# A change to a kernel

A Trainium2 kernel in raw Bass. Each change is traced through the code before it is run; then its result is given, and at the end why.

## The inputs

From the reference program:

~~~python
D_MODEL = 2048
BATCH = 1
SEQ = 512
DEPTH = 1
DEC_BATCH = 8
DEC_SEQ = 1
PAST_LEN = 256
PAGE_SIZE = 128
H_ATT = 8
DK_ATT = 64
DV_ATT = 128
H_RNN = 8
DK_RNN = 128
DV_RNN = 128
D_ATT = H_ATT * DV_ATT
D_RNN = H_RNN * DV_RNN
D_MIX = D_ATT + D_RNN
QK_ATT_W = H_ATT * 2 * DK_ATT
RNN_K_W = H_RNN * DK_RNN
IN_WIDTHS = (QK_ATT_W, QK_ATT_W, D_ATT, RNN_K_W, RNN_K_W, D_RNN, D_RNN)
D_IN = QK_ATT_W * 2 + D_ATT + RNN_K_W * 2 + D_RNN * 2
D_FF = 5632
CONV_W = 3
D_PLE = 256
ROPE_THETA = 10000.0
EPS = 1e-6
Q_BLOCK = 128
RNN_CHUNK = 16
NEG_INF = -1e30
kernel_name = "hymba_diffattn_hgrn2_convffn_step"
~~~

The reference program's inputs, by name, type and shape:

~~~text
x_prompt: float32 [1, 512, 2048]
x_sample: float32 [8, 1, 2048]
p_prompt: float32 [1, 1, 512, 256]
p_sample: float32 [1, 8, 1, 256]
cache_k: float32 [1, 20, 128, 8, 128]
cache_v: float32 [1, 20, 128, 8, 128]
state_rnn: float32 [1, 8, 8, 128, 128]
state_ffn_conv: float32 [1, 8, 2, 5632]
page_table: int32 [8, 2]
norm_mix: float32 [1, 2048]
w_in: float32 [1, 2048, 7168]
q_norm: float32 [1, 64]
k_norm: float32 [1, 64]
lam_q1: float32 [1, 64]
lam_k1: float32 [1, 64]
lam_q2: float32 [1, 64]
lam_k2: float32 [1, 64]
att_out_norm: float32 [1, 128]
rnn_out_norm: float32 [1, 128]
lower_bounds: float32 [2, 1024]
w_out: float32 [1, 2048, 2048]
norm_ffn: float32 [1, 2048]
w_gate: float32 [1, 2048, 5632]
w_up: float32 [1, 2048, 5632]
conv_w: float32 [1, 3, 5632]
conv_b: float32 [1, 5632]
w_down: float32 [1, 5632, 2048]
norm_ple: float32 [1, 2048]
w_ple_gate: float32 [1, 2048, 2048]
w_ple_proj: float32 [1, 256, 2048]
~~~

## The kernel

This version passes the check below. Parts that the changes do not touch are left out, as marked.

~~~python
from contextlib import ExitStack
import numpy as np
import concourse.bass as bass
from concourse import mybir
F32 = mybir.dt.float32
F32R = mybir.dt.float32r
I32 = mybir.dt.int32
ALU = mybir.AluOpType
ACT = mybir.ActivationFunctionType
AX = mybir.AxisListType
P = 128
D = 2048
SEQ = 512
NS = 8
T = SEQ + NS
TH = T // 2
# ... lines 17 to 19 left out
HEADS = 8
DK = 64
PAGE = 128
PAGES = 2
NPG = NS * PAGES
PAST = PAGE * PAGES
# ... lines 26 to 32 left out
SUB = 32
# ... lines 34 to 40 left out
COL_GROUPS = 4
GROUP_ROWS = P // COL_GROUPS
GROUP_STEP = GROUP_ROWS + 2
SPREAD = COL_GROUPS * GROUP_STEP
# ... lines 45 to 56 left out
C_FFN = C_OUT + OUT_CHUNKS
C_PLE = C_FFN + GROUPS * GROUP_CHUNKS
# ... lines 59 to 65 stand in the diff
RECURRENCE = {
    0: ["att_out"], 1: ["ssq_a"], 3: ["i_nat"], 7: ["kh_nat"], 9: ["upd"], 11: ["intra"], 14: ["rnn"], 16: ["s_upd"], 18: ["s_rnn"], 19: ["s_rnn_turn"], 20: ["ssq_r"],
}
HALVES = 2 * HEAD_CHUNKS
ROTATE_AT = {8: "rot_q", 12: "rot_k"}
K_PAGES_AT = {True: {10: range(NPG)}, False: {6: range(0, 6), 8: range(6, 11), 10: range(11, NPG)}}
V_PAGES_AT = {18: range(0, 6), 20: range(6, 11), 22: range(11, NPG)}
# ... lines 73 to 98 left out
    def task(self, name, it=0):
        b, i = self.at[name]
        return b, it * self.per + (self.start[b] + i + 1)
# ... lines 102 to 125 left out
def constants():
# ... lines 127 to 134 left out
    half = DK // 2
    inv = (np.float32(1.0) / np.power(np.float32(10000.0), np.arange(half, dtype=np.float32) * np.float32(2.0 / DK))).astype(np.float32)
    pos = np.concatenate([np.arange(SEQ), np.full(NS, PAST)]).astype(np.float32)
    ang = (inv[p % half][:, None] * pos[None, :]).astype(np.float32)
    put("cos", np.cos(ang).astype(np.float32))
    put("sin", (np.where(p % DK < half, 1.0, -1.0)[:, None] * np.sin(ang)).astype(np.float32))
# ... lines 141 to 144 left out
    put("sum_groups", (p[:, None] % GROUP_ROWS == np.arange(NS)[None, :]).astype(np.float32))
    put("delta8", np.tile(np.eye(NS, dtype=np.float32).reshape(1, -1), (P, 1)))
    put("delta_p", (p[:, None] % GROUP_ROWS == np.arange(NS // 2)[None, :]).astype(np.float32))
    put("group_head", (p[:, None] == np.arange(COL_GROUPS)[None, :] * GROUP_ROWS).astype(np.float32))
    group, row = p // GROUP_ROWS, p % GROUP_ROWS
    put("pairs", ((row[:, None] // 2 == np.arange(NS)[None, :]) & (group[:, None] == np.arange(NS)[None, :] % COL_GROUPS)).astype(np.float32))
# ... lines 151 to 154 left out
def program(nc, a, o):
    ctx = ExitStack()
    early, heads, late = ExitStack(), ExitStack(), ExitStack()
    def sem(name):
        return ctx.enter_context(nc.semaphore(name))
# ... lines 160 to 165 stand in the diff
    act2 = sb("act2", [P, KT, 2, T], F32R)
    act_lo, act_hi = act2[:, :, 0, :], act2[:, :, 1, :]
# ... lines 168 to 175 left out
    def K(name):
        at, w = _K[name]
        return const[:, at:at + w] if at < NKEPT else tables[:, at - NKEPT:at - NKEPT + w]
# ... lines 179 to 182 left out
    ident = K("ident")
# ... lines 184 to 190 left out
    rows_a = sb("rows_a", [P, P], into=early)
    rows_b = sb("rows_b", [P, 2, P], into=early)
# ... lines 193 to 204 stand in the diff
    v_nat = hb("v_nat", [P, 5, P])
    coef = hb("coef", [P, 1])
    lb = hb("lb", [P, HEADS])
    oml = hb("oml", [P, HEADS])
    lbt = hb("lbt", [P, 3, HEADS])
# ... lines 210 to 215 left out
    q_rot, k_rot = z_q, z_k
# ... lines 217 to 221 left out
    v_pages = k_pages
    s_p = hb("s_p", [P, PAST + 1])
    s_stat = hb("s_stat", [P, 5])
    w_sum = hb("w_sum", [P, NPG])
# ... lines 226 to 266 left out
    xT = lt("xT", [P, KT, T])
# ... lines 268 to 275 left out
    ffg = sb("ffg", [P, T + 2], into=ffn_)
# ... lines 277 to 289 left out
    M = [ctx.enter_context(nc.psum_tensor(f"scratch{i}", [P, 2, 512], F32)) for i in range(2)]
# ... lines 291 to 295 left out
    full = [sem(f"scratch{i}_full") for i in range(2)]
    free = [sem(f"scratch{i}_free") for i in range(2)]
    S = {}
    def flag(name):
        if name not in S:
            S[name] = sem(name)
        return S[name]
# ... lines 303 to 312 left out
    def pair_columns(ap):
        rows = ap.rearrange("p (j x) -> p j x", x=GROUP_STEP)[:, :, 0:2 * NS]
        return rows.rearrange("p j (a w) -> p a j w", w=2 * COL_GROUPS)[:, :, :, 0:2]
    scratch = Scratch()
# ... lines 317 to 326 left out
        scratch.base = [0, 0]
# ... lines 328 to 356 left out
    def _(sp):
# ... lines 358 to 370 left out
        def setup():
            sp.dma_start(const[:, :], a["consts"][:, 0:NKEPT]).then_inc(flag("const_in"), 16)
            rows = [("norm_mix", 0, 16), ("norm_ffn", 16, 16), ("norm_ple", 32, 16)]
# ... lines 374 to 393 left out
            for n, name in enumerate(("lam_q1", "lam_k1", "lam_q2", "lam_k2")):
                sp.dma_start(lamv[:, n, :], a[name].to_broadcast([P, DK])).then_inc(flag("lam_in"), 16)
# ... lines 396 to 410 left out
        def step(plan, it, h, r, pages):
            attention = any("ssq_q" in x for x in plan)
            recurrence = any("ssq_r" in x for x in plan)
            for s in range(HALVES):
# ... lines 415 to 437 left out
                        sp.wait_ge(flag("mix_a_done"), h)
                if attention and s in K_PAGES_AT[r is None]:
# ... lines 440 to 447 stand in the diff
                if recurrence and s == 8:
                    if not attention:
                        sp.wait_ge(flag("mix_a_done"), HEADS)
                    sp.dma_start(s_state[:, :, :], a["state_rnn"][0, :, bass.ds(r, 1), :, :].rearrange("b h k v -> k (b h) v")).then_inc(flag("s_state_in"), 16)
        pages = []
        def visit(what, arg):
            if what == "early":
                setup()
                for n in range(NPG):
                    pages.append(sp.value_load(pages_sb[0:1, n:n + 1], min_val=0, max_val=a["cache_k"].shape[1] - 1))
            elif what == "heads":
                plan, h0, h1 = arg
                if h0 == 0:
                    step(plan, 0, 0, None, pages)
                elif h1 == HEADS:
                    with sp.Fori(h0, h1) as h:
                        step(plan, h - 1, h, h - 1, pages)
# ... lines 465 to 496 left out
            elif what == "ffn":
                def group(g):
# ... lines 499 to 505 left out
                    rows = a["state_ffn_conv"][0].rearrange("b w f -> (b w) f")
                    for i in range(GF):
                        j = (i % 2) * GROUP_ROWS
                        sp.dma_start(conv_in[j:j + 2 * NS, i // 2, :], rows[:, bass.ds(g * (GF * P) + i * P, P)]).then_inc(flag("conv_in"), 16)
# ... lines 510 to 538 left out
    def _(pe):
# ... lines 540 to 544 left out
        def task(name, it, waits=(), counts=(), reads=()):
            b, v = scratch.task(name, it)
            if not isinstance(v, int) or v >= 2:
                pe.wait_ge(free[b], v - 1)
            others = [scratch.at[x][1] for x in reads if scratch.at[x][0] != b]
            if others:
                last = [x for x in reads if scratch.at[x] == (1 - b, max(others))][0]
                pe.wait_ge(*read(last, it))
            for f, n in waits:
                pe.wait_ge(flag(f), n)
            for sem_, n in counts:
                pe.wait_ge(sem_, n)
            return b
        def turn(out, in_, n):
            if n <= 32:
                return pe.matmul(out, in_, ident[0:n, 0:n], start=True, stop=True)
            return pe.transpose(out, in_, ident[0:n, 0:n])
        def wide(name, it, waits, lhsT, rhs):
            wide_into(task(name, it, waits), lhsT, rhs)
        def wide_into(b, lhsT, rhs):
            for half in range(2):
                mm = pe.matmul(M[b][:, half, 0:TH], lhsT, rhs[:, half * TH:(half + 1) * TH], start=True, stop=True)
            mm.then_inc(full[b], 1)
        def small(name, it, h, r):
            n = None if h is None else h + 1
            m = None if r is None else r + 1
            if name == "ssq_q":
# ... lines 572 to 583 stand in the diff
                    src = z_v
                elif name == "k_nat":
                    b = task(name, it, [("k_rot_done", n)])
                    src = k_rot
# ... lines 588 to 590 left out
                for j in range(4):
                    turn(M[b][:, 0, j * P:(j + 1) * P], src[:, j * P:(j + 1) * P], P)
                if name == "i_nat":
                    for x, part_ in ((0, src), (1, r_k)):
                        for j in range(2):
                            mm = pe.matmul(M[b][j * GROUP_ROWS:j * GROUP_ROWS + NS // 2, 1, x * P:(x + 1) * P],
                                           part_[:, SEQ + j * (NS // 2):SEQ + (j + 1) * (NS // 2)], ident, start=True, stop=True)
                else:
                    mm = turn(M[b][0:NS, 1, 0:P], src[:, SEQ:T], P)
                mm.then_inc(full[b], 1)
            elif name.startswith("score"):
                i = int(name[-1])
                w = (i + 1) * P
                b = task(name, it, [("q_rot_done", n), ("k_rot_done", n)])
                for m_ in range(2):
                    rows = slice(m_ * DK, (m_ + 1) * DK)
# ... lines 607 to 618 stand in the diff
                for j in range(i + 1):
                    mm = turn(M[b][:, 0, j * P:(j + 1) * P], wgt[:, j * P:(j + 1) * P], P)
                mm.then_inc(full[b], 1)
            elif name == "s_prob":
                b = task(name, it, [("s_p_done", n), ("v_two_done", n)])
                for y in range(2):
                    turn(M[b][:, 0, y * SPREAD:y * SPREAD + P], s_p[:, y * P:(y + 1) * P], P)
                turn(M[b][:, 1, 0:P], v_two[:, 0:P], P).then_inc(full[b], 1)
            elif name == "s_out":
                b = task(name, it, [("w_pad_done", n), ("new_w_done", n), ("v_pages_in", h * (NPG * 16) + NPG * 16)])
                for y in range(NPG):
                    j = y % COL_GROUPS
                    if y < COL_GROUPS:
                        w, rows = flat(w_pad[:, y:y + GROUP_ROWS // NS, :]), GROUP_ROWS
                    else:
                        w, rows = w_pad[:, y, :], NS
                    pe.matmul(M[b][j * GROUP_ROWS:j * GROUP_ROWS + rows, 0, 0:P], w, v_pages[:, y, :],
                              start=y < COL_GROUPS, stop=y >= NPG - COL_GROUPS + 1)
                pe.matmul(M[b][0:NS, 0, 0:P], new_w[:, :], new_v[:, :], start=False, stop=True).then_inc(full[b], 1)
            elif name == "s_turn":
                b = task(name, it, [], (), ["s_out"])
                pe.matmul(M[b][:, 0, 0:NS], s_o[:, :], K("sum_groups"), start=True, stop=True).then_inc(full[b], 1)
# ... lines 641 to 653 left out
            elif name == "intra":
                b = task(name, it, [("exp_km", r * SUBS + SUBS), ("r_qm_done", m)])
                for j in range(BLOCKS_T):
                    for i in reversed(range(SUBS)):
                        t = slice(j * P + i * SUB, j * P + (i + 1) * SUB)
                        for k in range(i + 1):
                            rows = slice(k * SUB, (k + 1) * SUB)
# ... lines 661 to 675 left out
            elif name == "s_upd":
                b = task(name, it, [("s_iexp_done", m)], (), ["i_nat"])
                for j in range(2):
                    rows = slice(j * GROUP_ROWS, j * GROUP_ROWS + NS // 2)
# ... lines 680 to 732 left out
        def token_sums():
# ... lines 734 to 736 left out
            for t in range(4):
                for t0, t1 in ((t * P, min(t * P + P, TH)), (max(t * P, TH), t * P + P)):
                    if t0 < t1:
                        half = t0 // TH
# ... lines 741 to 781 left out
        def visit(what, arg):
            nonlocal sum_task
            if what == "early":
# ... lines 785 to 787 left out
                turn(M[b][:, 0, 0:NROWS_A], rows_a[0:NROWS_A, :], NROWS_A).then_inc(full[b], 1)
# ... lines 789 to 838 left out
            elif what == "ffn":
                def sum_out():
                    sum_of_squares(SUM_EARLY + KT)
                def group(g):
                    def ff_block(f, first):
# ... lines 844 to 856 left out
                        turn(M[b][0:10, 0, 0:P], ffg[:, SEQ:SEQ + 10], P).then_inc(full[b], 1)
# ... lines 858 to 871 left out
            elif what == "ple":
                def y_turn(x, m):
# ... lines 874 to 876 left out
                    turn(M[b][0:NS, 1, 0:P], y_t[:, x, SEQ:T], P).then_inc(full[b], 1)
# ... lines 878 to 897 left out
                    ple(m, 0, (1, m - 1))
                    ple(m, 1, (0, m))
# ... lines 900 to 907 stand in the diff
    def _(act):
        def split(c, c2, slot, n=KC):
# ... lines 910 to 912 left out
            act.activation(w_hi[:, slot, 0:n, :], w_raw[:, slot, 0:n, :], ACT.Copy).then_inc(w_hi_ready, 1)
        def take(name, it, waits=()):
# ... lines 915 to 919 left out
        def func(out, in_, f, **kw):
            return act.activation(out, in_, f, **kw)
        def small(name, it, h, r):
            n = None if h is None else h + 1
            m = None if r is None else r + 1
            if name in ("ssq_q", "ssq_k", "ssq_r"):
# ... lines 926 to 935 left out
                ln = func(two(rr[:, :]), m_wide(b), ACT.Ln, scale=1.0 / count, bias=K("eps"))
                ln.then_inc(free[b], 1)
# ... lines 938 to 947 stand in the diff
                if h > 0:
                    act.wait_ge(flag(f"{name}_out"), h * 32)
                act.activation(dst[:, 0:4, :], M[b][:, 0, :].rearrange("p (j d) -> p j d", j=4), ACT.Copy)
                act.activation(dst[0:NS, 4, :], M[b][0:NS, 1, 0:P], ACT.Copy).then_inc(free[b], 1)
# ... lines 952 to 956 left out
            elif name.startswith("score"):
# ... lines 958 to 960 left out
                for m_ in range(2):
                    e = func(score[:, m_, 0:w], score[:, m_, 0:w], ACT.Exp, scale=SCALE, bias=neg_max[:, m_:m_ + 1],
                             accum_out=row_sum[:, m_:m_ + 1])
                e.then_inc(flag("exp_done"), 1)
            elif name.startswith("late_score"):
# ... lines 966 to 968 left out
                func(score[:, 1, 0:w], score[:, 1, 0:w], ACT.Copy, scale=row_lam[:, 0:1]).then_inc(flag("second_done"), 1)
# ... lines 970 to 973 left out
            elif name in ("w0", "w1", "w2", "w3"):
                i = int(name[-1])
                b = take(name, it)
                func(wT[:, i * (i + 1) // 2:(i + 1) * (i + 2) // 2, :], M[b][:, 0, 0:(i + 1) * P].rearrange("p (j q) -> p j q", j=i + 1), ACT.Copy).then_inc(free[b], 1)
            elif name == "s_out":
                b = take(name, it)
                func(s_o[:, :], M[b][:, 0, 0:P], ACT.Copy).then_inc(free[b], 1)
            elif name == "s_turn":
                b = take(name, it)
                func(oT[:, SEQ:T], M[b][:, 0, 0:NS], ACT.Copy).then_inc(free[b], 1)
            elif name == "att_out":
                b = take(name, it)
                func(oT[:, 0:SEQ], M[b][:, 0, :], ACT.Copy).then_inc(free[b], 1)
# ... lines 987 to 990 left out
            elif name == "i_nat":
                b = take(name, it)
                func(i_nat[:, 0:4, :], M[b][:, 0, :].rearrange("p (j d) -> p j d", j=4), ACT.Copy).then_inc(flag("i_nat_done"), 1)
                func(i_nat[0:2 * GROUP_ROWS, 4, :], M[b][0:2 * GROUP_ROWS, 1, 0:P], ACT.Copy)
                func(ks_nat[:, :], M[b][0:2 * GROUP_ROWS, 1, P:2 * P], ACT.Copy).then_inc(free[b], 1)
            elif name == "kh_nat":
                b = take(name, it)
                func(kh_nat[:, :, :], M[b][:, 0, :].rearrange("p (j d) -> p j d", j=4), ACT.Copy).then_inc(free[b], 1)
            elif name == "rnn":
                b = take(name, it)
                func(r_o[:, 0:SEQ], M[b][:, 0, :], ACT.Copy).then_inc(free[b], 1)
            elif name == "s_rnn_turn":
                b = take(name, it)
                func(r_o[:, SEQ:T], M[b][:, 0, 0:NS], ACT.Copy).then_inc(free[b], 1)
# ... lines 1005 to 1012 left out
        def mixed(k, src):
            func(act_hi[:, k, :], src, ACT.Copy).then_inc(flag("act_hi_ready"), 1)
# ... lines 1015 to 1017 left out
        def step(plan, it, h, r):
            for s in range(HALVES):
# ... lines 1020 to 1040 left out
                if r is not None and s == 0:
# ... lines 1042 to 1050 left out
                    func(r_e[:, :], r_k[:, 0:SEQ], ACT.Ln, bias=K("tiny")).then_inc(flag("log_k"), 1)
                if r is not None and s == 1:
                    b = take("ssq_a", it)
                    func(two(rr[:, :]), m_wide(b), ACT.Ln, scale=1.0 / P, bias=K("eps")).then_inc(free[b], 1)
# ... lines 1055 to 1067 left out
                    act.wait_ge(*evacuated("q", h))
                    func(sq[:, :], z_q[:, :], ACT.Square).then_inc(flag("sq_q"), 1)
# ... lines 1070 to 1075 stand in the diff
                if r is not None and s == 13:
                    act.wait_ge(*read("upd", it))
# ... lines 1078 to 1088 left out
        def operand(k, src, gain):
            func(column(act_hi, k), src, ACT.Copy, scale=gain).then_inc(flag("act_hi_ready"), 1)
# ... lines 1091 to 1096 left out
        def norm(b, v):
            act.wait_ge(full[b], v)
            func(two(R[:, :]), m_wide(b), ACT.Ln, scale=1.0 / D, bias=K("eps")).then_inc(free[b], 1)
# ... lines 1100 to 1123 left out
        def visit(what, arg):
            nonlocal norm_task
            if what == "early":
# ... lines 1127 to 1129 left out
                func(xT0[:, :, SEQ:T], M[b][:, 0, 0:KT * NS].rearrange("p (y c) -> p y c", y=KT), ACT.Copy).then_inc(free[b], 1)
                for t in range(4):
# ... lines 1132 to 1134 left out
                    func(xT0[:, 0:8, t * P:(t + 1) * P], M[b][:, :, :].rearrange("p a (y c) -> p (a y) c", y=4), ACT.Copy).then_inc(free[b], 1)
# ... lines 1136 to 1146 left out
                func(two(R[:, :]), m_wide(b), ACT.Ln, scale=1.0 / D, bias=K("eps")).then_inc(free[b], 1)
# ... lines 1148 to 1153 left out
                func(lbt[:, 0:2, :], lbt[:, 0:2, :], ACT.Exp).then_inc(flag("setup_e"), 1)
# ... lines 1155 to 1163 left out
            elif what == "out":
# ... lines 1165 to 1174 left out
                func(pT[:, :, 0:SEQ], M[b][:, :, :], ACT.Copy).then_inc(free[b], 1)
                b = take("ps_turn", 0)
                func(pT[:, :, SEQ:T], M[b][:, 0, 0:2 * NS].rearrange("p (a c) -> p a c", a=2), ACT.Copy).then_inc(free[b], 1)
# ... lines 1178 to 1180 left out
                func(pT_hi[:, :, :], pT[:, :, :], ACT.Copy).then_inc(flag("pT_hi_done"), 1)
# ... lines 1182 to 1192 left out
            elif what == "ffn":
                def group(g, final=False):
                    def ff_block(f, first):
# ... lines 1196 to 1203 left out
                        if first:
                            b = take("c_old", g)
                            func(conv_old[:, :, :, :].rearrange("p (x a) b w -> p a x (b w)", a=2),
                                 M[b][:, :, 0:PAIRS_F * 16].rearrange("p a (x r) -> p a x r", r=16), ACT.Copy).then_inc(free[b], 1)
# ... lines 1208 to 1211 left out
                        func(column(u_hi, f), ffu[:, :], ACT.Copy).then_inc(flag("u_hi_done"), 1)
                        b = take("c_new", n)
                        act.wait_ge(flag("conv_out"), g * 32 + 16)
                        func(conv_new[:, bass.ds(f * P, P)], M[b][0:10, 0, 0:P], ACT.Copy).then_inc(free[b], 1)
# ... lines 1216 to 1236 left out
            elif what == "ple":
# ... lines 1238 to 1240 left out
                def y_out(x, m):
# ... lines 1242 to 1246 left out
                    func(y_nat[0:NS, x, 4, :], M[b][0:NS, 1, 0:P], ACT.Copy).then_inc(free[b], 1)
# ... lines 1248 to 1273 left out
    def _(dve):
# ... lines 1275 to 1278 left out
        def take(name, it, waits=()):
# ... lines 1280 to 1284 left out
        def scaled(g, z, n):
            dve.tensor_tensor(low_part[:, :], low_sums(G[g]), R[:, 0:TA], ALU.mult).then_inc(g_low[g], 1)
            dve.tensor_tensor(z, high_sums(G[g]), R[:, :], ALU.mult).then_inc(g_free[g], 1)
            dve.wait_ge(g_low[g], n)
            dve.wait_ge(g_free[g], n)
            dve.tensor_tensor(z[:, 0:TA], z[:, 0:TA], low_part[:, :], ALU.add).then_inc(g_sum[g], 1)
        def added(g, x, n):
            dve.tensor_tensor(x, high_sums(G[g]), x, ALU.add).then_inc(g_low[g], 1)
            dve.wait_ge(g_low[g], n)
            dve.tensor_tensor(x[:, 0:TA], low_sums(G[g]), x[:, 0:TA], ALU.add).then_inc(g_free[g], 1)
# ... lines 1295 to 1298 left out
        def small(name, it, h, r):
            n = None if h is None else h + 1
            m = None if r is None else r + 1
            if name in ("ssq_q", "ssq_k"):
                z, gain, i = (z_q, ROWS_A["q"], 1) if name == "ssq_q" else (z_k, ROWS_A["k"], 2)
                dve.wait_ge(flag("rr_q" if i == 1 else "rr_k"), n)
                dve.scalar_tensor_tensor(zn[:, :], z[:, :], vec(gain), rr[:, :], ALU.mult, ALU.mult).then_inc(flag("zn_done"), 1)
                dve.wait_ge(flag("zn_done"), h * 2 + i)
                dve.tensor_tensor(z[:, :], zn[:, :], K("cos"), ALU.mult).then_inc(flag("cos_done"), 1)
            elif name in ("rot_q", "rot_k"):
                z, dst, i, sig = (z_q, q_rot, 1, "q_rot_done") if name == "rot_q" else (z_k, k_rot, 2, "k_rot_done")
                half = DK // 2
                for j in range(0, P, half):
                    src, out = slice(j, j + half), slice(j ^ half, (j ^ half) + half)
                    t = dve.tensor_tensor(rot[out, :], zn[src, :], K("sin")[src, :], ALU.mult)
                t.then_inc(flag("sin_done"), 1)
                dve.wait_ge(flag("sin_done"), h * 2 + i)
# ... lines 1316 to 1328 stand in the diff
                    t = dve.tensor_copy(pair_columns(v_two[:, :])[:, :, :, m_:m_ + 1].rearrange("p a j o -> p a (j o)"),
                                        z_v[:, SEQ:T].rearrange("p (a j) -> p a j", j=COL_GROUPS))
                t.then_inc(flag("v_two_done"), 1)
            elif name.startswith("score"):
# ... lines 1333 to 1339 left out
                for m_ in range(2):
                    t = dve.tensor_tensor_reduce(score[:, m_, 0:w], M[b][:, m_, 0:w], K("causal")[:, SEQ - w:SEQ], 1.0, -3e38,
                                                 ALU.add, ALU.max, row_max[:, m_:m_ + 1])
                t.then_inc(free[b], 1)
                dve.wait_ge(free[b], scratch.task(name, it)[1])
                dve.tensor_scalar(neg_max[:, :], row_max[:, :], -SCALE, None, ALU.mult).then_inc(flag("neg_max_done"), 1)
            elif name.startswith("late_score"):
# ... lines 1347 to 1352 left out
                dve.tensor_tensor(row_lam[:, :], row_inv[:, 1:2], lam[:, :], ALU.mult).then_inc(flag("row_lam_done"), 1)
# ... lines 1354 to 1357 left out
                dve.scalar_tensor_tensor(wgt[:, 0:w], score[:, 0, 0:w], row_inv[:, 0:1], score[:, 1, 0:w],
                                         ALU.mult, ALU.subtract).then_inc(flag("wgt_done"), 1)
            elif name == "s_score":
                b = take(name, it)
                dve.tensor_reduce(s_stat[:, 0:1], M[b][:, 0, 0:CP], AX.X, ALU.max).then_inc(flag("s_raw_max"), 1)
                dve.wait_ge(flag("s_raw_max"), n)
                dve.tensor_scalar(s_stat[:, 1:2], s_stat[:, 0:1], -SCALE, None, ALU.mult).then_inc(flag("s_max_done"), 1)
# ... lines 1365 to 1367 left out
                dve.tensor_tensor(s_stat[:, 4:5], s_stat[:, 3:4], coef[:, :], ALU.mult).then_inc(flag("s_coef"), 1)
                dve.wait_ge(flag("s_coef"), n)
                dve.tensor_scalar(s_p[:, :], s_p[:, :], s_stat[:, 4:5], None, ALU.mult).then_inc(flag("s_p_done"), 1)
                dve.wait_ge(flag("s_p_done"), n)
                dve.tensor_scalar(new_w[:, :], K("pairs"), s_p[:, PAST:PAST + 1], None, ALU.mult).then_inc(flag("new_w_done"), 1)
# ... lines 1373 to 1385 left out
            elif name == "ssq_a":
                dve.wait_ge(flag("rr_a"), n)
                dve.scalar_tensor_tensor(mix_a[:, :], oT[:, :], gain_a[:, 0:1], rr[:, :], ALU.mult, ALU.mult).then_inc(flag("mix_a_done"), 1)
            elif name == "intra":
# ... lines 1390 to 1392 left out
                dve.tensor_tensor(intra[:, :, :], intra[:, :, :],
                                  K("pairs_in").unsqueeze(1).broadcast_to([P, BLOCKS_T, P]), ALU.mult).then_inc(flag("intra_done"), 1)
            elif name == "upd":
                b = take(name, it, [("exp_b", m)])
                for j in range(BLOCKS_T):
# ... lines 1398 to 1402 left out
                    t = dve.scalar_tensor_tensor(state[:, j, :], state[:, j - 1, :], r_e[:, j * P + P - 1:j * P + P], u, ALU.mult, ALU.add)
# ... lines 1404 to 1408 left out
                half = [2 * GROUP_ROWS, NS // 2, P]
                dve.tensor_tensor(s_iexp[:, :, :], i_nat[0:2 * GROUP_ROWS, 4:5, :].broadcast_to(half),
                                  K("delta_p")[0:2 * GROUP_ROWS, :].unsqueeze(2).broadcast_to(half), ALU.mult).then_inc(flag("s_iexp_done"), 1)
            elif name == "s_upd":
                b = take(name, it, [("f_s_done", m), ("s_state_in", r * 16 + 16)])
                for y in range(NS):
                    t = dve.scalar_tensor_tensor(s_state[:, y, :], s_state[:, y, :], f_s[:, y:y + 1],
                                                 M[b][:, y // 4, (y % 4) * P:(y % 4 + 1) * P], ALU.mult, ALU.add)
# ... lines 1417 to 1420 left out
            elif name == "late_ssq_r":
                dve.wait_ge(flag("rr_r"), m)
                dve.scalar_tensor_tensor(r_o[:, :], r_o[:, :], vec(ROWS_A["rnn"]), rr[:, :], ALU.mult, ALU.mult).then_inc(flag("r_normed"), 1)
# ... lines 1424 to 1429 stand in the diff
                    name = BLOCKS[s // 4 - 1]
                    evacuate(name, h, {"q": z_q, "k": z_k, "v": z_v, "f": z_f, "i": z_i, "r": z_r}[name])
# ... lines 1432 to 1451 left out
                if r is not None and s == 0:
                    dve.wait_ge(flag("sig_f"), r + 1)
                    dve.tensor_scalar(z_f[:, :], z_f[:, :], oml[:, bass.ds(r, 1)], lb[:, bass.ds(r, 1)], ALU.mult, ALU.add).then_inc(flag("f_done"), 1)
                    dve.wait_ge(flag("f_done"), r + 1)
                    dve.tensor_copy(f_s[:, :], z_f[:, SEQ:T]).then_inc(flag("f_s_done"), 1)
                    dve.tensor_scalar(r_k[:, :], r_k[:, :], oml[:, bass.ds(r, 1)], None, ALU.mult).then_inc(flag("r_k_done"), 1)
                    dve.wait_ge(flag("sig_g"), r + 1)
                    dve.tensor_tensor(z_g[:, :], z_g[:, :], r_g[:, :], ALU.mult).then_inc(flag("r_gate"), 1)
# ... lines 1460 to 1462 left out
                        scan = dve.tensor_tensor_scan(r_b[:, t], K("ones"), r_kh[:, t], 0.0, ALU.mult, ALU.add)
# ... lines 1464 to 1471 left out
                if r is not None and s == 2:
                    rb = r_b[:, :].rearrange("p (c t) -> p c t", t=P)
                    rs = r_b[:, :].rearrange("p (c t) -> p c t", t=SUB)
                    dve.tensor_tensor(r_qm[:, :].rearrange("p (c t) -> p c t", t=SUB), rs,
                                      rs[:, :, MID:MID + 1].broadcast_to([P, SEQ // SUB, SUB]), ALU.subtract).then_inc(flag("b_mid"), 1)
                    rk = r_e[:, :].rearrange("p (c t) -> p c t", t=P)
                    for i in range(SUBS):
                        w, mid = (i + 1) * SUB, i * SUB + MID
                        dve.tensor_tensor(r_km(i), rb[:, :, mid:mid + 1].broadcast_to([P, BLOCKS_T, w]), rk[:, :, 0:w],
                                          ALU.subtract).then_inc(flag("mid_b"), 1)
                    small("ssq_a", it, r, None)
                if r is not None and s == 4:
                    dve.wait_ge(flag("exp_mid"), r + 1)
                    dve.tensor_tensor(r_qm[:, :], z_r[:, 0:SEQ], r_qm[:, :], ALU.mult).then_inc(flag("r_qm_done"), 1)
                if r is not None and s == 6:
                    dve.wait_ge(flag("exp_b"), r + 1)
                    dve.wait_ge(flag("r_qm_done"), r + 1)
                    dve.tensor_tensor(r_qd, z_r[:, 0:SEQ], r_e[:, :], ALU.mult).then_inc(flag("r_qd_done"), 1)
                if s == PAD_AT:
                    pad(it)
                if h is not None and s in ROTATE_AT:
                    small(ROTATE_AT[s], it, h, r)
# ... lines 1494 to 1499 stand in the diff
        def mixed(k, src):
            dve.wait_ge(flag("act_hi_ready"), KT + k + 1)
# ... lines 1502 to 1506 left out
        def operand(k, src, gain, n):
            dve.wait_ge(flag("act_hi_ready"), n)
            dve.scalar_tensor_tensor(column(act_lo, k), src, gain, column(act_hi, k).bitcast(F32), ALU.mult, ALU.subtract).then_inc(flag("act_lo_ready"), 1)
        def operand_of(row, k, n):
            operand(k, column(xT, k), vecs[:, bass.ds(ROWS_A[row] + k, 1)], n)
        def add_squares(n, slot):
# ... lines 1513 to 1515 left out
            dve.tensor_tensor(sq_sum[:, :], sq_sum[:, :], sqx[:, slot, :], ALU.add).then_inc(flag("sq_sum_done"), 1)
        def zero_sum(n):
            dve.memset(sq_sum[:, :], 0.0).then_inc(flag("sum_zeroed"), 1)
            dve.wait_ge(flag("sum_zeroed"), n)
# ... lines 1520 to 1523 left out
        def visit(what, arg):
            if what == "early":
# ... lines 1526 to 1539 left out
                parts = [x_sq[:, i, 0:4].unsqueeze(2).broadcast_to([P, 4, P]) for i in range(2)]
                dve.tensor_tensor(x_sums[:, :, :], parts[0], parts[1], ALU.add).then_inc(flag("sq_sum_done"), 1)
                parts = [x_sq[0:NS, i, 4:5].broadcast_to([NS, P]) for i in range(2)]
                dve.tensor_tensor(xs_sums, parts[0], parts[1], ALU.add).then_inc(flag("sq_sum_done"), 1)
# ... lines 1544 to 1550 left out
                dve.wait_ge(flag("lam_in"), 64)
                for i in range(2):
# ... lines 1553 to 1579 stand in the diff
                    step(plan, 0, 0, None)
                elif h1 == HEADS:
# ... lines 1582 to 1585 left out
            elif what == "out":
# ... lines 1587 to 1604 left out
                        operand_of("norm_ffn", it * 2 + (x - KC), it * 2 + (2 * KT + x - KC + 1))
                pad(0)
# ... lines 1607 to 1614 stand in the diff
                        def w(i):
                            return vecs[:, bass.ds(n + COL_CW[i], 1)]
# ... lines 1617 to 1625 left out
                        scaled(0, ffg[:, 2:T + 2], g * g_per_group + f + (g_ffn[0] + 1))
                        low(c0 + (C_FFN + 3), 1)
                        dve.wait_ge(g_sum[0], n + (HEADS * PER_HEAD[0] + 1))
                        linked(dve.tensor_scalar(ffc[:, :], ffg[:, 2:T + 2], w(2), w(3), ALU.mult, ALU.add), 1)
                        linked(dve.scalar_tensor_tensor(ffc[:, 0:SEQ], ffg[:, 1:SEQ + 1], w(1), ffc[:, 0:SEQ], ALU.mult, ALU.add), 2)
                        linked(dve.scalar_tensor_tensor(ffc[:, 0:SEQ], ffg[:, 0:SEQ], w(0), ffc[:, 0:SEQ], ALU.mult, ALU.add), 3)
# ... lines 1632 to 1635 left out
                        linked(dve.scalar_tensor_tensor(ffc[:, SEQ:T], past[1], w(1), ffc[:, SEQ:T], ALU.mult, ALU.add), 4)
                        dve.scalar_tensor_tensor(ffc[:, SEQ:T], past[0], w(0), ffc[:, SEQ:T], ALU.mult, ALU.add).then_inc(flag("ffc_done"), 1)
# ... lines 1638 to 1643 left out
                        dve.tensor_tensor(ffu[:, :], ffu[:, :], ffs[:, :], ALU.mult).then_inc(flag("ffu_done"), 1)
                        dve.wait_ge(flag("u_hi_done"), n + 1)
                        dve.tensor_tensor(column(u_lo, f), ffu[:, :], column(u_hi, f).bitcast(F32), ALU.subtract).then_inc(flag("u_done"), 1)
                def down(g, final=False):
                    dve.memset(sq_sum[:, :], 0.0).then_inc(flag("sum_zeroed"), 1)
                    with dve.Fori(0, KT // 2) as m:
                        for x in range(2):
                            c0 = g * GROUP_CHUNKS + m * 4
                            low(c0 + (C_FFN + FF_CHUNKS + 2 * x + 2), 0)
                            dve.wait_ge(w_used, c0 + (C_FFN + FF_CHUNKS + 2 * x + 2))
# ... lines 1654 to 1660 stand in the diff
                ff_block(0, 0)
                with dve.Fori(1, GF) as f:
# ... lines 1663 to 1673 left out
            elif what == "ple":
                def ple(m, x, first=False, last=False):
# ... lines 1676 to 1688 left out
                    dve.tensor_tensor(low_part[:, :], low_sums(M[b]), gate[:, 0:TA], ALU.mult).then_inc(flag("pp_low"), 1)
                    dve.wait_ge(flag("pp_low"), n + 1)
                    dve.tensor_tensor(gate[:, :], high_sums(M[b]), gate[:, :], ALU.mult).then_inc(free[b], 1)
                    dve.wait_ge(free[b], scratch.task(f"pp{x}", m)[1])
                    dve.tensor_tensor(gate[:, 0:TA], gate[:, 0:TA], low_part[:, :], ALU.add).then_inc(flag("pp_done"), 1)
# ... lines 1694 to 1697 left out
                    dve.tensor_tensor(y_t[:, x, :], column(xT, n), gate[:, :], ALU.add).then_inc(flag("y_done"), 1)
# ... lines 1699 to 1707 left out
    def _(pool):
        def visit(what, arg):
            if what == "early":
                pool.wait_ge(flag("xT_written"), 16)
# ... lines 1712 to 1718 stand in the diff
_INS = ["x_prompt", "x_sample", "p_prompt", "p_sample", "cache_k", "cache_v", "state_rnn", "state_ffn_conv", "page_table",
        "norm_mix", "w_in", "q_norm", "k_norm", "lam_q1", "lam_k1", "lam_q2", "lam_k2", "att_out_norm", "rnn_out_norm",
# ... lines 1721 to 1748 left out
~~~

## The check

Each version is built for the chip and then run in the instruction-level simulator with its race detector on. The run must end, and the outputs must be finite and agree with the reference within bounds. A version can fail by a data race, a semaphore race, a deadlock, NaN or inf, wrong values, a read of memory that it has not written, or a refusal by the build. The simulator fills memory that was never written with NaN and refuses most reads of bytes that still belong to an earlier tile.

## Change 1, to the kernel above

~~~diff
--- before.py
+++ after.py
@@ -59,7 +59,7 @@
 C_END = C_PLE + PLE_CHUNKS
 ATTENTION = {
     6: ["ssq_q"], 10: ["ssq_k"],
-    13: ["pages0"], 14: ["pages1", "v_nat"], 15: ["k_nat", "score0"],
+    11: ["q_turn"], 14: ["v_nat"], 15: ["k_nat", "score0"],
     16: ["s_score"], 17: ["score1"], 18: ["w0"], 19: ["s_prob", "score2", "w1"],
     21: ["score3"], 22: ["w2"], 24: ["w3", "s_out"], 25: ["s_turn"],
 }
@@ -160,6 +160,7 @@
     def sb(name, shape, dt=F32, into=ctx):
         return into.enter_context(nc.sbuf_tensor(name, shape, dt))
     mix_d = nc.dram_tensor("mix_scratch", [KT, P, T], F32, kind="Internal").ap()
+    q_d = nc.dram_tensor("q_scratch", [HEADS, NS * P], F32, kind="Internal").ap()
     xt_d = nc.dram_tensor("x_scratch", [KT, P, T], F32, kind="Internal").ap()
     const = sb("const", [P, NKEPT])
     vecs = sb("vecs", [P, NCOLS])
@@ -193,12 +194,13 @@
     early.close()
     def hb(name, shape, dt=F32):
         return sb(name, shape, dt, heads)
-    kT = hb("kT", [P, NS, PAST + 1])
+    q_nat = hb("q_nat", [NS, P])
+    q_all = hb("q_all", [P, NS, P])
+    s_raw = hb("s_raw", [P, PAGES, SPREAD])
+    qk_new = hb("qk_new", [P, SPREAD])
+    hb("room", [P, 6, P])
     score = hb("score", [P, 2, SEQ])
     wgt = hb("wgt", [P, SEQ])
-    q_padded = hb("q_pad", [P, NS * GROUP_STEP])
-    q_pad = q_padded[:, 0:NS * GROUP_ROWS].rearrange("p (b c) -> p b c", b=NS)
-    q_cells = q_padded[:, :].rearrange("p (b c) -> p b c", b=NS)
     k_pages = hb("k_pages", [P, NPG, P])
     k_nat = hb("k_nat", [P, 5, P])
     wT = hb("wT", [P, 10, P])
@@ -440,8 +442,7 @@
                     for n in K_PAGES_AT[r is None][s]:
                         sp.dma_start(k_pages[:, n, :], a["cache_k"][0, bass.ds(pages[n], 1), :, bass.ds(h, 1), :].rearrange("g t h d -> (g t) (h d)")).then_inc(flag("k_pages_in"), 16)
                 if attention and s == 18:
-                    b, v = scratch.task("pages1", it)
-                    sp.wait_ge(full[b], v)
+                    sp.wait_ge(flag("s_raw_done"), h + 1)
                 if attention and s in V_PAGES_AT:
                     for n in V_PAGES_AT[s]:
                         sp.dma_start(v_pages[:, n, :], a["cache_v"][0, bass.ds(pages[n], 1), :, bass.ds(h, 1), :].rearrange("g t h d -> (g t) (h d)")).then_inc(flag("v_pages_in"), 16)
@@ -572,12 +573,9 @@
                 wide(name, it, [("sq_q", n)], K("ones64"), sq)
             elif name == "ssq_k":
                 wide(name, it, [("sq_k", n)], K("ones64"), sq)
-            elif name in ("pages0", "pages1"):
-                i = int(name[-1])
-                b = task(name, it, [("k_pages_in", h * (NPG * 16) + NPG * 16)])
-                for y in range(8):
-                    mm = turn(M[b][:, y // 4, (y % 4) * P:(y % 4 + 1) * P], k_pages[:, i * 8 + y, :], P)
-                mm.then_inc(full[b], 1)
+            elif name == "q_turn":
+                b = task(name, it, [("q_rot_done", n)])
+                turn(M[b][0:NS, 0, 0:P], q_rot[:, SEQ:T], P).then_inc(full[b], 1)
             elif name in ("v_nat", "k_nat", "i_nat"):
                 if name == "v_nat":
                     b = task(name, it, [], [evacuated("v", h)])
@@ -607,12 +605,10 @@
                     mm = pe.matmul(M[b][:, m_, 0:w], q_rot[rows, i * P:(i + 1) * P], k_rot[rows, 0:w], start=True, stop=True)
                 mm.then_inc(full[b], 1)
             elif name == "s_score":
-                b = task(name, it, [("q_pad_done", n), ("kT_new_done", n)], (), ["pages0", "pages1"])
-                for y in range(NS):
-                    j = y % COL_GROUPS
-                    mm = pe.matmul(M[b][j * GROUP_ROWS:(j + 1) * GROUP_ROWS, 0, 0:PAST + 1], q_pad[:, y, :], kT[:, y, :],
-                                   start=y < COL_GROUPS, stop=y >= NS - COL_GROUPS)
-                mm.then_inc(full[b], 1)
+                b = task(name, it, [("s_raw_done", n), ("qk_new_done", n)])
+                for y in range(PAGES):
+                    turn(M[b][:, 0, y * P:(y + 1) * P], s_raw[:, y, 0:P], P)
+                pe.matmul(M[b][:, 0, PAST:PAST + 1], qk_new[:, 0:P], K("ones")[:, 0:1], start=True, stop=True).then_inc(full[b], 1)
             elif name in ("w0", "w1", "w2", "w3"):
                 i = int(name[-1])
                 b = task(name, it, [("wgt_done", h * 4 + (i + 1))])
@@ -900,8 +896,6 @@
                 y_turn(1, KT // 2 - 1)
         phases(visit)
     CP = (PAST + 1)
-    def pages_view(b):
-        return M[b][:, :, :].rearrange("p a (y t) -> p (a y) t", y=2)
     def column(tile, k, n=1):
         return tile[:, bass.ds(k, n), :].rearrange("p a b -> p (a b)")
     @block.scalar
@@ -938,10 +932,13 @@
                 act.wait_ge(free[b], v)
                 sig = {"ssq_q": "rr_q", "ssq_k": "rr_k", "ssq_r": "rr_r"}[name]
                 func(rr[:, :], rr[:, :], ACT.Exp, scale=-0.5).then_inc(flag(sig), 1)
-            elif name in ("pages0", "pages1"):
-                i = int(name[-1])
+            elif name == "q_turn":
                 b = take(name, it)
-                func(kT[:, i * 4:(i + 1) * 4, 0:PAST], pages_view(b), ACT.Copy).then_inc(free[b], 1)
+                if h > 0:
+                    act.wait_ge(flag("q_out"), h * 16)
+                func(q_nat[:, :], M[b][0:NS, 0, 0:P], ACT.Copy).then_inc(free[b], 1)
+                act.wait_ge(free[b], scratch.task(name, it)[1])
+                act.dma_start(q_d[h:h + 1, :].rearrange("o (y c) -> (o y) c", y=NS), q_nat[:, :]).then_inc(flag("q_out"), 16)
             elif name in ("k_nat", "v_nat"):
                 dst, outs = (k_nat, ("k_prompt", "k_sample")) if name == "k_nat" else (v_nat, ("v_prompt", "v_sample"))
                 b = take(name, it)
@@ -1070,6 +1067,11 @@
                 if h is not None and s == 8:
                     act.wait_ge(*evacuated("k", h))
                     func(sq[:, :], z_k[:, :], ACT.Square).then_inc(flag("sq_k"), 1)
+                if h is not None and s == 13:
+                    act.wait_ge(flag("q_out"), h * 16 + 16)
+                    if h > 0:
+                        act.wait_ge(flag("s_raw_done"), h)
+                    act.dma_start(q_all[:, :, :].rearrange("p y c -> p (y c)"), q_d[h:h + 1, :].to_broadcast([P, NS * P])).then_inc(flag("q_all_in"), 16)
                 for name in plan[s]:
                     if name not in ("ssq_a", "att_out"):
                         small(name, it, h, r)
@@ -1316,13 +1318,12 @@
                 dve.wait_ge(flag("cos_done"), h * 2 + i)
                 dve.tensor_tensor(dst[:, :], z[:, :], rot[:, :], ALU.add).then_inc(flag(sig), 1)
                 dve.wait_ge(flag(sig), n)
-                if name == "rot_q":
+                if name == "rot_k":
                     for m_ in range(2):
                         half = slice(m_ * DK, (m_ + 1) * DK)
-                        t = dve.tensor_copy(q_cells[half, :, m_:m_ + 1].rearrange("p b o -> p (b o)"), q_rot[half, SEQ:T])
-                    t.then_inc(flag("q_pad_done"), 1)
-                else:
-                    dve.tensor_copy(kT[:, :, PAST:PAST + 1].rearrange("p b o -> p (b o)"), k_rot[:, SEQ:T]).then_inc(flag("kT_new_done"), 1)
+                        q_, k_ = [x[half, SEQ:T].rearrange("p (a j) -> p a j", j=COL_GROUPS) for x in (q_rot, k_rot)]
+                        t = dve.tensor_tensor(pair_columns(qk_new[:, :])[half, :, :, m_:m_ + 1].rearrange("p a j o -> p a (j o)"), q_, k_, ALU.mult)
+                    t.then_inc(flag("qk_new_done"), 1)
             elif name == "v_nat":
                 dve.wait_ge(*evacuated("v", h))
                 for m_ in range(2):
@@ -1424,6 +1425,20 @@
                 dve.wait_ge(flag("r_normed"), m)
                 dve.wait_ge(flag("r_gate"), m)
                 dve.tensor_tensor(mix_r[:, :], r_o[:, :], z_g[:, :], ALU.mult).then_inc(flag("mix_r_done"), 1)
+        def page_scores(h):
+            dve.wait_ge(flag("k_pages_in"), (h + 1) * NPG * 16)
+            dve.wait_ge(flag("q_all_in"), (h + 1) * 16)
+            half = NPG // 2
+            for a in range(2):
+                pages = k_pages[:, a * half:(a + 1) * half, :].rearrange("p (y g) c -> p y g c", g=PAGES)
+                qs = q_all[:, a * COL_GROUPS:(a + 1) * COL_GROUPS, :].unsqueeze(2).broadcast_to([P, COL_GROUPS, PAGES, P])
+                dve.tensor_tensor(pages, pages, qs, ALU.mult).then_inc(flag("pages_times_q"), 1)
+            for a in range(2):
+                pages = k_pages[:, a * half:(a + 1) * half, :].rearrange("p (y g) (m d) -> p y g m d", g=PAGES, m=2)
+                dve.wait_ge(flag("pages_times_q"), h * 2 + a + 1)
+                for g in range(PAGES):
+                    t = dve.tensor_reduce(pair_columns(s_raw[:, g, :])[:, a, :, :], pages[:, :, g, :, :], AX.X, ALU.add)
+            t.then_inc(flag("s_raw_done"), 1)
         def step(plan, it, h, r):
             for s in range(HALVES):
                 if h is not None and s % 4 == 0 and s > 0:
@@ -1494,6 +1509,8 @@
                 for name in plan[s]:
                     if name != "ssq_a":
                         small(name, it, h, r)
+                if h is not None and s == 14:
+                    page_scores(h)
             if r is not None and h is not None:
                 dve.wait_ge(flag("state_out"), r * 16 + 16)
                 dve.wait_ge(flag("mix_r_out"), r * 16 + 16)
@@ -1553,27 +1570,27 @@
                     dve.tensor_tensor_reduce(lamv[:, 2 * i, :], lamv[:, 2 * i, :], lamv[:, 2 * i + 1, :], 1.0, 0.0,
                                              ALU.mult, ALU.add, lams[:, i:i + 1]).then_inc(flag("setup_a"), 1)
                 rows = [vec(ROWS_A[x], HEADS) for x in ("lb0", "lb1")]
-                dve.tensor_tensor(lbt[:, 2, :], rows[0], rows[1], ALU.max).then_inc(flag("lb_max"), 1)
-                dve.wait_ge(flag("lb_max"), 1)
+                dve.tensor_tensor(lbt[:, 2, :], rows[0], rows[1], ALU.max).then_inc(flag("setup_d"), 1)
+                dve.wait_ge(flag("setup_d"), 1)
                 for i in range(2):
                     dve.tensor_tensor(lbt[:, i, :], rows[i], lbt[:, 2, :], ALU.subtract).then_inc(flag("setup_a"), 1)
                 dve.wait_ge(flag("setup_e"), 2)
                 dve.tensor_tensor(lam[:, :], lams[:, 2:3], lams[:, 3:4], ALU.subtract).then_inc(flag("setup_d"), 1)
-                dve.wait_ge(flag("setup_d"), 1)
+                dve.wait_ge(flag("setup_d"), 2)
                 dve.tensor_scalar(lam[:, :], lam[:, :], LAM_INIT, None, ALU.add).then_inc(flag("setup_d"), 1)
-                dve.wait_ge(flag("setup_d"), 2)
+                dve.wait_ge(flag("setup_d"), 3)
                 dve.scalar_tensor_tensor(coef[:, :], K("coef")[:, 1:2], lam[:, 0:1], K("coef")[:, 0:1], ALU.mult, ALU.add).then_inc(flag("setup_d"), 1)
                 dve.tensor_tensor(lbt[:, 2, :], lbt[:, 0, :], lbt[:, 1, :], ALU.add).then_inc(flag("setup_d"), 1)
-                dve.wait_ge(flag("setup_d"), 4)
+                dve.wait_ge(flag("setup_d"), 5)
                 dve.reciprocal(lbt[:, 1, :], lbt[:, 2, :]).then_inc(flag("setup_d"), 1)
-                dve.wait_ge(flag("setup_d"), 5)
+                dve.wait_ge(flag("setup_d"), 6)
                 dve.tensor_tensor(lb[:, :], lbt[:, 0, :], lbt[:, 1, :], ALU.mult).then_inc(flag("setup_d"), 1)
-                dve.wait_ge(flag("setup_d"), 6)
+                dve.wait_ge(flag("setup_d"), 7)
                 dve.tensor_scalar(oml[:, :], lb[:, :], -1.0, 1.0, ALU.mult, ALU.add).then_inc(flag("setup_d"), 1)
                 dve.tensor_scalar(gain_a[:, :], vec(ROWS_A["att"]), 1.0 - LAM_INIT, None, ALU.mult).then_inc(flag("setup_d"), 1)
-                dve.wait_ge(flag("setup_d"), 8)
+                dve.wait_ge(flag("setup_d"), 9)
                 dve.wait_ge(flag("R_ready"), 1)
-                dve.wait_ge(flag("zeros_set"), 2)
+                dve.wait_ge(flag("zeros_set"), 3)
             elif what == "heads":
                 plan, h0, h1 = arg
                 if h0 == 0:
@@ -1607,8 +1624,8 @@
                 for k in range(KC, KT):
                     operand_of("norm_ffn", k, 2 * KT + k + 1)
             elif what == "ffn":
-                dve.memset(ffg[:, 0:2], 0.0).then_inc(flag("conv_zero"), 1)
-                dve.wait_ge(flag("conv_zero"), 1)
+                dve.memset(ffg[:, 0:2], 0.0).then_inc(flag("sum_zeroed"), 1)
+                dve.wait_ge(flag("sum_zeroed"), 2)
                 def ff_block(g, f):
                         n = g * GF + f
                         c0 = g * GROUP_CHUNKS + f * 4
@@ -1654,7 +1671,7 @@
                             col = column(xT, m * 2 + x)
                             added(x, col, g * g_per_group + m + (g_ffn[x] + GF + 1))
                             low(c0 + (C_FFN + FF_CHUNKS + 2 * x + 3), 1)
-                            dve.wait_ge(flag("sum_zeroed"), g + 2)
+                            dve.wait_ge(flag("sum_zeroed"), g + 3)
                             add_squares(g * KT + m * 2 + (SUM_EARLY + KT + x), x)
                             if final:
                                 operand_of("norm_ple", m * 2 + x, m * 2 + (3 * KT + x + 1))
@@ -1712,7 +1729,8 @@
                 pool.wait_ge(flag("act_lo_ready"), KT)
                 pool.wait_ge(flag("sq_sum_done"), SUM_EARLY)
                 pool.wait_ge(flag("tables_in"), 16)
-                nc.gpsimd.memset(q_padded[:, :], 0.0).then_inc(flag("zeros_set"), 1)
+                nc.gpsimd.memset(s_raw[:, :, :], 0.0).then_inc(flag("zeros_set"), 1)
+                nc.gpsimd.memset(qk_new[:, :], 0.0).then_inc(flag("zeros_set"), 1)
                 nc.gpsimd.memset(v_two[:, :], 0.0).then_inc(flag("zeros_set"), 1)
         phases(visit)
     ctx.close()
~~~

### Trace

1. Hunks in order.
- ATTENTION: `pages0` and `pages1` leave slots 13 and 14; `q_turn` enters slot 11.
- DRAM `q_d` [8, 1024] is added.
- heads allocations: `kT` and `q_padded` go; `q_nat`, `q_all`, `s_raw`, `qk_new` and `room` come.
- SP slot 18 waits on `s_raw_done` instead of `full[b]` of `pages1`.
- PE: `q_turn` is a transpose; `s_score` becomes two transposes plus one one-column matmul.
- ACT: `q_turn` copy and store to `q_d`; slot 13 broadcast load of `q_all`.
- DVE: `qk_new` in `rot_k`; `page_scores` after slot 14.
- Setup: `lb_max` folds into `setup_d`, `conv_zero` into `sum_zeroed`, and `zeros_set` goes to 3.

2. Space. The old sizes per partition are kT 8·257·4 = 8224, score 4096, wgt 2048 and q_padded 8·34·4 = 1088, in all 15456 bytes. The new ones are q_nat 512, q_all 4096, s_raw 2·136·4 = 1088, qk_new 544, room 3072, score 4096 and wgt 2048, also 15456. `k_pages` and everything after it keep their addresses.

3. Can the Pool memsets hit a live early buffer? `s_raw` now lies at offset 4608 and `qk_new` at 5696 of the reused region. Pool first waits on `xT_written`, `act_lo_ready` KT, `sq_sum_done` and `tables_in`, the waits that also guarded `q_padded`. The exact early layout is left out; the printed waits cover the input and its operands. DVE waits `zeros_set` 3, which equals the three memsets.

4. Scratch count. The attention tasks were 18 and are now 17. With 11 recurrence tasks the joint step goes from 29 to 28. `self.per` is one number for both banks, so does parity matter? `pad(it)` is called in every plan, and the old plans had 18, 29 and 11 tasks, so it already served both even and odd totals. Its body is left out. The code computes task values by name, and the reads list naming the old tasks is gone.

5. q path, h=0. DVE slot 8 finishes `q_rot` and increments `q_rot_done` to 1. PE slot 11 waits for 1 and transposes [128, 8] into M[b][0:8, 0, 0:128]. ACT takes it, copies to `q_nat`, waits on `free[b]` for its own copy, then stores to q_d row 0, with `q_out` at 16. At slot 13 ACT waits `q_out` 16 and loads `q_all`. The Trainium skill's DMA page says queue order does not order dependent DMAs; the full-count wait does so here. h=3: the q_nat rewrite waits `q_out` 48, and the q_all rewrite waits `s_raw_done` 3, after head 2's products were read. h=7: the load waits `q_out` 128. Each row of q_d is written once. Only one DMA is in flight per semaphore.

6. `q_d[h:h+1, :]` with h the head number: is it legal? Other printed head indices use `bass.ds`, and only this one is a bare slice. Its length is (h+1)−h = 1. No printed line shows a refusal; this remains a build risk. `if h > 0` with the same h already stands in the k_nat branch.

7. page_scores, operands. `pages` is [P,4,2,128], and qs has steps 128, 0, 1: three free dimensions, which match the three 3-D patterns of tensor_tensor if the partition is apart from them. The reduce input is [P,4,2,64] and the output is [P,4,2]. All are SBUF fp32 starting at partition 0. Legal as far as printed.

8. page_scores, ordering. DVE waits `k_pages_in` (h+1)·256 and `q_all_in` (h+1)·16. The products increment `pages_times_q` to 2h+1 and 2h+2. The reduces wait for 2h+1, then 2h+2, so the same-engine read after write has its semaphore, as the skill's Vector engine page requires. The last of four in-order reduces raises `s_raw_done`. SP waits h+1 before V pages overwrite `k_pages`. K pages of the next head wait `mix_a_done` as before.

9. Index mapping. The old view had page n = 2·seq + g, and the new `(y g)` with g=2 is the same. Column = 34j + 8a + m for y = 4a + j. `pairs` wants group j and row 2y+m, so partition 32j + 8a + 2j + m, the same number. The largest is 102+8+1 = 111, inside 0:P. Transposing s_raw[:, g, 0:P] puts token t at column g·128+t, as kT did. Columns without a head stay zero from the memset, like the zero queries before.

10. New token term. For m=0, rows 0..63 of qk_new column m get q·k; rows 64..127 stay zero there. The matmul with a ones column sums each half correctly into column 256. `K("ones")` already exists for the scan. Both q_rot and k_rot were waited on before the product, by `dve.wait_ge(flag(sig), n)` in each rotation.

11. PSUM in `s_score`: three writes with start at columns 0, 128 and 256 of one bank. A later start clears bits, not data, and nothing accumulates; all 257 columns on 128 partitions are written. The final matmul increments `full[b]`, and matmuls complete in order.

12. Reuse. Head h+1 writes qk_new at slot 12 and s_raw at slot 14. DVE took `s_score` of head h from `full[b]` before that, so the PE reads are over. z_q is likewise rewritten only after DVE took the score tasks, which follow `q_turn` on PE.

13. Deadlock? DVE slot 14 needs ACT slot 13 and SP slot 10. ACT slot 13 needs only `q_out` and the previous head's `s_raw_done`. PE slot 16 needs DVE slot 14, and SP slot 18 needs the same. ACT's upd wait comes after the load. No cycle is seen.

14. Setup counts: max 1, lam 2, add 3, coef 4, lbt sum 5, reciprocal 6, lb 7, oml 8, gain 9. The waits 1, 2, 3, 5, 6, 7, 9 match. `sum_zeroed`: the old wait g+2 implies one earlier increment, so the ffg memset makes 2 and down(0) makes 3 = g+3. All increments come from DVE in order.

15. Weighing. No fault is established. The riskiest new access is the V load over pages still being multiplied and reduced, closed by `sp.wait_ge(flag("s_raw_done"), h + 1)`. The residual risks are the bare slice and the unseen `pad`. The forecast is a pass.

Verdict before the run: it passes the check (chance of passing: 80 in 100).

### Result

The version passed the check. It also gave the right result on a Trainium2 chip.

## Why change 1 passed

A near version failed with a data race:

~~~text
RaceCondition: Single-core race (core 0)
READ(wT) without proper synchronization with prior op WRITE(xT) that updates x_back11 to 16, but this READ only waited on x_back11 >= 0. The prior op is SDMA packets on HWDGE queue of SP (qSPDynamicHW) engines 0,1,2,3,4,5,6,7,8,9,10,11,12,13,14,15 (#418 on engine 0).
Prior Instruction I-628 :  SP DMACopy out=[dt.float32@xT_set+5720:[[8320, 128], [1, 520]]] in=[dt.float32@x_scratch_set+732160:[[520, 128], [1, 520]]] queue=qSPDynamicHW mode=Copy oob_is_err=True cce_op=AluOpType.bypass single_packet=False ant_dge_precooked=True  update:S[x_back11]+=16
[cut]
~~~

From that version to this one:

~~~diff
--- before.py
+++ after.py
@@ -199,4 +199,5 @@
     s_raw = hb("s_raw", [P, PAGES, SPREAD])
     qk_new = hb("qk_new", [P, SPREAD])
+    hb("room", [P, 6, P])
     score = hb("score", [P, 2, SEQ])
     wgt = hb("wgt", [P, SEQ])
~~~

The place most easily broken is the address map of the heads region. With `kT` and `q_padded` gone and `q_nat`, `q_all`, `s_raw` and `qk_new` in, `hb("room", [P, 6, P])` adds 3072 bytes. Old and new sums before `k_pages` are then both 15456 bytes per partition, so `k_pages`, `k_nat` and `wT` stay where they were.

The near version lacks only that line, so `wT` sits 3072 bytes lower. Its message reports a READ of `wT` unordered with the SP DMA that writes `xT` at element 5720, which is column 11 (11·520), bytes 22880 to 24960 of a row. `wT` starts 23136 bytes into the new buffers there, and 26208 with `room`. If `xT` starts where that group starts (its base is left out), column 11 hits `wT` only without `room`. Likely the early reload of `xT` was cut to stop below `wT`; that code is not printed.

The rule comes from the message: a compute instruction's read and a DMA write of shared bytes need synchronization between them, and this read "only waited on x_back11 >= 0". In the passing kernel, placement kept the pair apart.

Inside the attention step, `sp.wait_ge(flag("s_raw_done"), h + 1)` keeps V pages off `k_pages` until the reduces end.

The trace in hindsight. The forecast was right. Step 2 decided it: 8224+4096+2048+1088 and 512+4096+1088+544+3072+4096+2048 both give 15456, so later heads buffers do not move. It did not say why that matters, and the last step ranked the V load first instead of the later `xT` reload over `wT`. Step 4 rested on the left-out `pad` and step 3 on the left-out early layout. The pass settles, for these versions, the bare slice `q_d[h:h+1, :]` of step 6 and the 17-task and 28-task counts of step 4. The correct result on the chip was given separately.

To carry over. When buffers are removed or resized in a region that a later phase reuses, sum the bytes ahead of each buffer that stays, and check that early DMA writes of the later phase still miss those that are being read.
